# A change to a kernel

A Trainium2 kernel in Tile. Each change is traced through the code before it is run; then its result is given, and at the end why.

## The inputs

From the reference program:

~~~python
D_MODEL = 1024
BATCH = 1
SEQ = 1024
DEPTH = 1
NSA_HEADS = 8
NSA_KV_HEADS = 2
NSA_HEAD_DIM = 64
NSA_GROUP = NSA_HEADS // NSA_KV_HEADS
NSA_WIDTH = NSA_HEADS * NSA_HEAD_DIM
NSA_KV_WIDTH = NSA_KV_HEADS * NSA_HEAD_DIM
CMP_BLOCK = 32
CMP_STRIDE = 16
CMP_HIDDEN = 256
SEL_BLOCK = 64
N_SELECT = 8
WINDOW = 512
QUERY_BLOCK = 64
GDN_HEADS = 4
GDN_HEAD_DIM = 128
GDN_WIDTH = GDN_HEADS * GDN_HEAD_DIM
GDN_CONV = 4
GDN_CHUNK = 64
MIX_WIDTH = NSA_WIDTH + GDN_WIDTH
D_FF = 2816
FFN_CONV = 3
EPS = 1e-6
SPLIT_SIZES = (NSA_WIDTH, 6 * NSA_KV_WIDTH, 3 * NSA_HEADS, 3 * GDN_WIDTH, GDN_WIDTH, GDN_HEADS, GDN_HEADS)
IN_WIDTH = sum(SPLIT_SIZES)
SPLIT_POINTS = tuple(int(v) for v in np.cumsum(SPLIT_SIZES)[:-1])
kernel_name = "hymba_nsa_gdn_convffn"
_drawn_inputs = setup_inputs
def setup_inputs(seed: int = 0) -> dict:
    key = jax.random.key(seed)
    ks = jax.random.split(key, 24)
    L = DEPTH
    f32 = jnp.float32
    nrm = lambda k, shape, scale: jax.random.normal(k, shape, f32) * scale
    dt = jnp.exp(jax.random.uniform(ks[13], (L, GDN_HEADS), f32, np.log(1e-3), np.log(1e-1)))
    return {
        "x": nrm(ks[0], (BATCH, SEQ, D_MODEL), 1.0),
        "norm_mix": 1.0 + nrm(ks[1], (L, D_MODEL), 0.02),
        "w_in": nrm(ks[2], (L, D_MODEL, IN_WIDTH), D_MODEL ** -0.5),
        "cmp_pos_k": nrm(ks[3], (L, CMP_BLOCK, NSA_HEAD_DIM), 0.1),
        "cmp_pos_v": nrm(ks[4], (L, CMP_BLOCK, NSA_HEAD_DIM), 0.1),
        "cmp_k_w1": nrm(ks[5], (L, CMP_BLOCK * NSA_HEAD_DIM, CMP_HIDDEN), (CMP_BLOCK * NSA_HEAD_DIM) ** -0.5),
        "cmp_k_b1": nrm(ks[6], (L, CMP_HIDDEN), 0.01),
        "cmp_k_w2": nrm(ks[7], (L, CMP_HIDDEN, NSA_HEAD_DIM), CMP_HIDDEN ** -0.5),
        "cmp_v_w1": nrm(ks[8], (L, CMP_BLOCK * NSA_HEAD_DIM, CMP_HIDDEN), (CMP_BLOCK * NSA_HEAD_DIM) ** -0.5),
        "cmp_v_b1": nrm(ks[9], (L, CMP_HIDDEN), 0.01),
        "cmp_v_w2": nrm(ks[10], (L, CMP_HIDDEN, NSA_HEAD_DIM), CMP_HIDDEN ** -0.5),
        "nsa_norm": 1.0 + nrm(ks[11], (L, NSA_WIDTH), 0.02),
        "gdn_conv": nrm(ks[12], (L, GDN_CONV, 3 * GDN_WIDTH), GDN_CONV ** -0.5),
        "gdn_a_log": jnp.log(jax.random.uniform(ks[14], (L, GDN_HEADS), f32, 1.0, 16.0)),
        "gdn_dt_bias": dt + jnp.log(-jnp.expm1(-dt)),
        "gdn_norm": 1.0 + nrm(ks[15], (L, GDN_HEAD_DIM), 0.02),
        "w_out": nrm(ks[16], (L, MIX_WIDTH, D_MODEL), MIX_WIDTH ** -0.5),
        "norm_ffn": 1.0 + nrm(ks[17], (L, D_MODEL), 0.02),
        "ffn_up": nrm(ks[18], (L, D_MODEL, 2 * D_FF), D_MODEL ** -0.5),
        "ffn_conv": nrm(ks[19], (L, FFN_CONV, 2 * D_FF), FFN_CONV ** -0.5),
        "ffn_down": nrm(ks[20], (L, D_FF, D_MODEL), D_FF ** -0.5),
        "norm_final": 1.0 + nrm(ks[21], (D_MODEL,), 0.02),
    }
def setup_inputs(seed=0):
    import zlib
    import numpy as np
    out = dict(_drawn_inputs(seed))
    spreads = {}
    factors = {'cmp_pos_k': 2.844,
     'cmp_k_b1': 8.0,
     'cmp_v_b1': 5.808,
     'nsa_norm': 4.494,
     'gdn_norm': 8.0,
     'norm_ffn': 4.633,
     'norm_final': 2.748}
    for name, (base, spread) in spreads.items():
        noise = np.random.default_rng([zlib.crc32(name.encode()), seed]).standard_normal(out[name].shape)
        drawn = base * np.exp(spread * noise) if base else spread * noise
        out[name] = jnp.asarray(drawn.astype(out[name].dtype))
    for name, factor in factors.items():
        out[name] = (out[name] * factor).astype(out[name].dtype)
    return out
~~~

## The kernel

This version passes the check below. Parts that the changes do not touch are left out, as marked.

~~~python
from contextlib import ExitStack
import numpy as np
import concourse.bass as bass
import concourse.tile as tile
from concourse import mybir
from concourse._compat import with_exitstack
F32 = mybir.dt.float32
F32R = mybir.dt.float32r
BF16 = mybir.dt.bfloat16
AF = mybir.ActivationFunctionType
ALU = mybir.AluOpType
AX = mybir.AxisListType
PSUM = bass.MemoryType.PSUM
DRAM = bass.MemoryType.DRAM
P = 128
# ... lines 16 to 21 left out
EPS = 1e-6
NEG = -1.0e30
# ... lines 24 to 72 left out
def interleave(gens, part=None):
    live = [[0, n, g] for g, n in gens]
    while live:
        e = min(live, key=lambda e: (e[0] + 0.5) / e[1])
        e[0] += 1
        if next(e[2], live) is live or (e[2] is part and e[0] >= e[1]):
# ... lines 79 to 84 left out
def split_weight(K, src, n=1024, low=None, pool=None, tags=("wh", "wl"), bufs=None, wr=None):
# ... lines 86 to 90 left out
    nc.scalar.activation(wh, raw, AF.Copy)
# ... lines 92 to 100 left out
def rsqrt_col(K, out, in_, n, scale, bias):
    nc = K.nc
    nc.vector.tensor_scalar(out=out, in0=in_, scalar1=scale, scalar2=bias, op0=ALU.mult, op1=ALU.add)
    nc.gpsimd.tensor_tensor(out=out, in0=out, in1=K.mhalf[:, 0:n], op=ALU.pow)
def norm_transpose(K, tiles, get_tile, put, pool, psum, tag, banks, xtile=None):
    nc = K.nc
    xs = {}
    ps = {}
# ... lines 109 to 132 left out
def norm_one(K, xt, pool, psum, put):
    xn = pool.tile([P, DM], F32, name="nt_xn", tag="nt_xn", bufs=5)
    norm_tile(K, xt, xn, pool)
    for k0 in range(0, NK, 4):
        ps = psum.tile([P, 4, P], F32, name="nt_ps", tag="px")
        for k in range(4):
            K.nc.tensor.transpose(ps[:, k, :], xn[:, (k0 + k) * P:(k0 + k + 1) * P], K.ident)
        for k in range(4):
            put(k0 + k, ps[:, k, :])
def put_parts(K, h, l, ps, g):
    K.nc.scalar.activation(h, ps, AF.Copy, scale=g)
    K.nc.vector.scalar_tensor_tensor(out=l, in0=ps, scalar=g, in1=h.bitcast(F32), op0=ALU.mult, op1=ALU.subtract)
def proj_block(K, w, b):
    wh, wl = w
    ps = K.pp.tile([P, 512], F32, name="proj_ps", tag="proj")
# ... lines 148 to 151 left out
def gdn_gates(K, b, tp, psum):
# ... lines 153 to 156 left out
    nc.scalar.activation(sg, K.G[:, tt, 0:28], AF.Exp, scale=-1.0)
# ... lines 158 to 164 left out
    nc.scalar.activation(y, ax, AF.Exp, scale=-1.0)
# ... lines 166 to 184 left out
    ps = psum.tile([P, 4, 16], F32, name="g_ps", tag="ga", bufs=1)
# ... lines 186 to 196 left out
    ps = K.pg.tile([P, 4, P], F32, name="tr_ps", tag="ga", bufs=1)
# ... lines 198 to 201 left out
    return K.gt.tile([P, P], F32, name="junk", tag="junk")
def gdn_pre(K, p):
# ... lines 204 to 210 left out
    for t in (2 * p, 2 * p + 1):
# ... lines 212 to 223 left out
        for h in range(4):
            nc.vector.tensor_tensor_reduce(out=B[:, h], in0=kk[:, h, 0, :], in1=K.dmask, op0=ALU.mult, op1=ALU.add,
                                           scale=1.0, scalar=EPS, accum_out=sm[:, 0, h:h + 1])
# ... lines 227 to 280 left out
def gdn_solve(K, t, st):
# ... lines 282 to 291 left out
    for c in range(2):
# ... lines 293 to 296 left out
        nc.scalar.activation(qs[64 * c + 32:64 * c + 64], qps[r], AF.Copy)
# ... lines 298 to 311 left out
    nc.scalar.activation(vv, ups, AF.Copy)
    nc.vector.tensor_copy(wq[:, :, 0:64], wps[:, :, 0:64])
    nc.scalar.activation(wq[:, :, 192:256], wps[:, :, 64:128], AF.Copy)
    st.u = vv
def gdn_scan(K, t, st):
# ... lines 317 to 323 left out
    for c in range(2):
# ... lines 325 to 330 left out
        nc.scalar.activation(o[r], m[ro], AF.Copy)
# ... lines 332 to 337 left out
        K.S = S
# ... lines 339 to 342 left out
def gdn_out(K, t, st):
# ... lines 344 to 352 left out
    ps = K.pg.tile([P, 4, P], F32, name="ot_ps", tag="gb", bufs=2)
# ... lines 354 to 360 left out
    nc.scalar.activation(mg[:, :, 0:P], mx, AF.Copy)
    nc.gpsimd.tensor_tensor(out=mg[:, :, P:2 * P], in0=mx, in1=mg[:, :, 0:P].bitcast(F32), op=ALU.subtract)
    nc.sync.dma_start(K.d_mix[t], st.wq)
def seven(K, o, D, T, bank, rows, order, sums):
# ... lines 365 to 368 left out
    def product(ps, a, b, first=True):
# ... lines 370 to 372 left out
    def copy(out, ps):
        nc.scalar.activation(out, ps, AF.Copy)
# ... lines 375 to 391 left out
    copy(fa[:, t1], x)
def pair_sums(K, ra, rb, ss, split):
    nc = K.nc
    def comb(out, x, y, op):
        nc.vector.tensor_tensor(out=out, in0=x, in1=y, op=op)
    a11, a12, a21, a22 = ra[:, 0:512], ra[:, 512:], rb[:, 0:512], rb[:, 512:]
    o1 = split(ra, 0)
    s2, s3 = ss[:, 0:512], ss[:, 512:]
    comb(s3, a11, a21, ALU.subtract)
    comb(a21, a21, a22, ALU.add)
    comb(s2, a21, a11, ALU.subtract)
    o2 = split(ss, 1)
    o3 = split(rb, 2)
    comb(a12, a12, s2, ALU.subtract)
    return (*o1, *o2, *o3, *split(a12, 3))
def both_parts(K, pool, tags, src, eng, n=1024):
    nc = K.nc
    h = pool.tile([P, n], F32R, name="op_h", tag=tags[0], bufs=tags[2])
    nc.scalar.activation(h, src, AF.Copy)
    l = pool.tile([P, n], F32R, name="op_l", tag=tags[1], bufs=tags[2])
    K.last_split = eng.tensor_tensor(out=l, in0=src, in1=h.bitcast(F32), op=ALU.subtract)
    return [(h[:, c:c + 512], l[:, c:c + 512]) for c in range(0, n, 512)]
def conv_tiles(K, T, wp):
    nc, A = K.nc, K.A
    D = [[(K.hH[:, k, t], K.hL[:, k, t]) for k in ks] for ks, t in
         ((range(4), slice(0, 512)), (range(4, 8), slice(0, 512)), (range(4, 8), slice(512, 1024)))]
    with ExitStack() as st:
        rp = st.enter_context(K.tc.tile_pool(name="rows", bufs=1))
        pp = st.enter_context(K.tc.tile_pool(name="pcv", bufs=2, space=PSUM))
        bank = lambda n: pp.tile([P, 512], F32, name="cv_ps", tag=n)
        def load(pool, ct, bufs):
            w = pool.tile([P, DM], F32, name="w_raw", tag="raw", bufs=bufs)
            nc.sync.dma_start(w, A["w_gdn"][ct])
            return w
        def split(src, j):
            if j % 2:
                return both_parts(K, wp, ("oh", "ol", 2), src, nc.vector, 1024 if j == 1 else 512)
            return both_parts(K, K.wp, ("wh", "wl", 2), src, nc.vector if j else nc.gpsimd)
        def prepare(ct):
            ra, rb = load(K.wr, ct, 2), load(wp, ct + 1, 1)
            return pair_sums(K, ra, rb, wp.tile([P, DM], F32, name="ss", tag="ss"), split)
        def convolve(ct, row):
            tap = lambda j: K.vec[:, V_GCONV + ct * 4 + j:V_GCONV + ct * 4 + j + 1]
            acc = rp.tile([P, SEQ], F32, name="cv_acc", tag="cv_acc")
            nc.scalar.activation(acc, row[:, 3:], AF.Copy, scale=tap(3))
            for j in (2, 1, 0):
                nc.vector.scalar_tensor_tensor(out=acc, in0=row[:, j:j + SEQ], scalar=tap(j), in1=acc,
                                               op0=ALU.mult, op1=ALU.add)
            nc.scalar.activation(row[:, 3:], acc, AF.Silu)
            nc.sync.dma_start(K.d_kqv[:, (1, 0, 2)[ct // 4], ct % 4, :], row[:, 3:])
        ops = [prepare(0)]
        for ct in range(0, 12, 2):
            rows = [rp.tile([P, 3 + SEQ], F32, name="row", tag="row", bufs=4) for _ in range(2)]
            for r in rows:
                nc.gpsimd.memset(r[:, 0:3], 0.0)
            seven(K, ops.pop(), D, T, bank, rows, (0, 1), lambda: ops.append(prepare(ct + 2)) if ct < 10 else None)
            for n in range(2):
                convolve(ct + n, rows[n])
def value_block(K, tiles, ws, pool, psum):
    nc = K.nc
    for i in tiles:
        ps = psum.tile([P, 288], F32, name="vg_ps", tag="vg")
        tok = slice(i * P, (i + 1) * P)
        terms = []
        for k in range(NK):
            wh, wl = ws[k // 3]
            s = slice((k % 3) * 288, (k % 3) * 288 + 288)
            terms.append((K.hH[:, k, tok], K.hL[:, k, tok], wh[:, s], wl[:, s]))
        mm3(nc, ps, terms)
        vs = pool.tile([P, 256], F32, name="vs", tag="vs")
        nc.scalar.activation(vs, ps[:, 0:256], AF.Copy)
        nc.sync.dma_start(K.d_v[:, i, :], vs)
        nc.vector.tensor_copy(K.G[:, i, :], ps[:, 256:288])
def value_weights(K, pool, j):
    nc = K.nc
    n = min(3, NK - 3 * j) * 288
    return split_weight(K, K.A["w_vg"][:, j * 864:j * 864 + n], n, nc.gpsimd if j else nc.vector, pool, ("vh", "vl"), 3, pool)
def z_tile(K, h):
    nc = K.nc
    w = split_weight(K, K.A["w_z"][h])
# ... lines 472 to 478 stand in the diff
    K.pp = ctx.enter_context(tc.tile_pool(name="pp", bufs=2, space=PSUM))
    hp = ctx.enter_context(tc.tile_pool(name="hT", bufs=1, side="right"))
    K.hH = hp.tile([P, NK, SEQ], F32R, name="hH")
    K.hL = hp.tile([P, NK, SEQ], F32R, name="hL")
    tmp = ExitStack()
    tp = tmp.enter_context(tc.tile_pool(name="tsum", bufs=1, side="right"))
    b12, t2 = ([tp.tile([P, 512], F32, name=f"{n}{k}") for k in range(4)] for n in ("b12", "t2"))
    def put_late(k, ps):
        g = gain(k)
        put_parts(K, K.hH[:, k, 512:1024], K.hL[:, k, 512:1024], ps, g)
        if k < 4:
            nc.scalar.activation(b12[k], ps, AF.Copy, scale=g)
        else:
            nc.vector.scalar_tensor_tensor(out=t2[k - 4], in0=ps, scalar=g, in1=b12[k - 4], op0=ALU.mult,
                                           op1=ALU.subtract)
    def sums():
        def split(j, k, src, eng):
            h, l = T[j][k]
            nc.scalar.activation(h, src, AF.Copy)
            eng.tensor_tensor(out=l, in0=src, in1=h.bitcast(F32), op=ALU.subtract)
        def add(out, x, k, t, op):
            for y in (K.hH, K.hL):
                nc.vector.tensor_tensor(out=out, in0=x, in1=y[:, k, t].bitcast(F32), op=op)
                x = out
        t0 = slice(0, 512)
        for k in range(4):
            split(2, k, t2[k], nc.vector)
            add(t2[k], t2[k], k, t0, ALU.add)
            add(b12[k], b12[k], k, t0, ALU.subtract)
            split(1, k, t2[k], nc.vector)
            split(0, k, b12[k], nc.gpsimd)
            nc.vector.tensor_tensor(out=t2[k], in0=K.hH[:, 4 + k, t0].bitcast(F32), in1=t2[k], op=ALU.subtract)
            nc.vector.tensor_tensor(out=t2[k], in0=t2[k], in1=K.hL[:, 4 + k, t0].bitcast(F32), op=ALU.add)
            split(3, k, t2[k], nc.gpsimd)
    with ExitStack() as st:
        px = st.enter_context(tc.tile_pool(name="px", bufs=4, space=PSUM))
        pv = st.enter_context(tc.tile_pool(name="pv", bufs=2, space=PSUM))
        xp = st.enter_context(tc.tile_pool(name="xp", bufs=1, side="right"))
        def get_x(i):
            xt = xp.tile([P, DM], F32, name="xt", tag="xt", bufs=4)
            nc.sync.dma_start(xt, A["x"][i * P:(i + 1) * P, :])
            return xt
        vw = st.enter_context(tc.tile_pool(name="vw", bufs=3, side="right"))
        vsp = st.enter_context(tc.tile_pool(name="vs", bufs=2, side="right"))
        xs, ws = [], []
        nc.sync.dma_start(K.ident, A["consts"][:, 0:P])
        for n in "xvwxwwxxc":
            if n == "x":
                xs.append(get_x(len(xs)))
            elif n == "w":
                ws.append(value_weights(K, vw, len(ws)))
            elif n == "v":
                nc.sync.dma_start(K.vec, A["vec"])
            else:
                load_constants(K)
        wt = pv.tile([P, 288], F32, name="warm", tag="vg")
        for _ in range(17):
            nc.tensor.matmul(wt[:, 0:P], K.ones, K.ones, start=True, stop=True)
        gain = lambda k: K.vec[:, V_NMIX + k:V_NMIX + k + 1]
        for i in range(4):
            norm_one(K, xs[i], xp, px, lambda k, ps: put_parts(
                K, K.hH[:, k, i * P:(i + 1) * P], K.hL[:, k, i * P:(i + 1) * P], ps, gain(k)))
            value_block(K, [i], ws, vsp, pv)
        norm_transpose(K, range(4, 8), get_x, put_late, xp, px, "px", 4)
        value_block(K, range(4, 8), ws, vsp, pv)
    pairs = ctx.enter_context(ExitStack())
    mkT = lambda j: pairs.enter_context(tc.tile_pool(name=f"T{j}", bufs=1))
    T = [[tuple(p.tile([P, 512], F32R, name=f"T{n}{j}{k}") for n in "hl") for k in range(4)]
         for j in range(4) for p in [mkT(j)]]
    cw = pairs.enter_context(tc.tile_pool(name="cw", bufs=1))
    with ExitStack() as st:
        K.scr = st.enter_context(tc.tile_pool(name="scz", bufs=2, side="right"))
        gp = st.enter_context(tc.tile_pool(name="gate", bufs=1, side="right"))
        gps = st.enter_context(tc.tile_pool(name="pgate", bufs=1, space=PSUM))
        z_tile(K, 0)
# ... lines 554 to 563 stand in the diff
    with ExitStack() as st:
        K.scr = st.enter_context(tc.tile_pool(name="scr", bufs=2))
        K.pg = st.enter_context(tc.tile_pool(name="pg", bufs=2, space=PSUM))
        K.ps = st.enter_context(tc.tile_pool(name="psc", bufs=1, space=PSUM))
        mk = lambda n, b: st.enter_context(tc.tile_pool(name=n, bufs=b, side="right"))
        K.gw, K.gl, K.gp, K.gs, K.gt, gx = (mk(*a) for a in (("gw", 4), ("gl", 2), ("gp", 4), ("gsm", 1), ("gt", 1),
                                                             ("gx", 1)))
        K.Zx = []
        for i in range(2):
            K.Zx.append(gx.tile([P, 4, P], F32, name=f"Zx{i}"))
        K.zt = gx.tile([P, 4, 32], F32, name="zt")
        K.qs = gx.tile([P, 4, 32], F32, name="qs")
        for tl in K.Zx + [K.qs]:
            nc.gpsimd.memset(tl, 0.0)
        S = K.gt.tile([P, 4, P], F32, name="S", tag="S", bufs=2)
        nc.vector.memset(S, 0.0)
# ... lines 580 to 585 stand in the diff
            for p in range(-2, NT // 2):
                if p + 2 < NT // 2:
                    sts += gdn_pre(K, p + 2)
                    gdn_blocks(K, p + 2)
                for a in pair(p + 1):
                    gdn_scale(*a)
                for a in pair(p + 1):
                    gdn_solve(*a)
                for a in pair(p):
                    gdn_scan(*a)
                for a in pair(p):
                    gdn_out(*a)
        for _ in fill:
            pass
    mk = lambda n, b, **kw: K.lctx.enter_context(tc.tile_pool(name=n, bufs=b, **kw))
    kp, vp, K.aq = mk("ks", 1), mk("vst", 1), mk("aq", 2)
    K.kst = [[kp.tile([P, SEQ], F32R, name=f"kst{w}{g}") for g in range(2)] for w in range(2)]
    for w, g in ((1, 0), (0, 0), (1, 1), (0, 1)):
        nc.sync.dma_start(K.kst[w][g].bitcast(F32), K.d_ks[:, w, g, :])
    K.vst = vp.tile([P, NT, 2, 2, P], F32R, name="vst")
    K.cat = vp.tile([P, C_END - C_WM], F32, name="cat")
    nc.sync.dma_start(K.cat, A["consts"][:, C_WM:])
    K.masks = vp.tile([P, 2, P], BF16, name="masks")
    for n, src in enumerate((K.ident, K.cat[:, 512:640])):
        nc.gpsimd.tensor_copy(K.masks[:, n], src)
    vr = ctx.enter_context(tc.tile_pool(name="vraw", bufs=4, side="right"))
    for j in range(4):
        raw = vr.tile([P, 2, 2, 2, 64], F32, name="v_raw", tag="v_raw")
        nc.sync.dma_start(raw.rearrange("p t b g d -> p t (b g d)"), K.d_v[:, 2 * j:2 * j + 2, :])
        d = slice(2 * j, 2 * j + 2)
        nc.scalar.activation(K.vst[:, d, :, :, 0:64], raw, AF.Copy)
        nc.gpsimd.tensor_tensor(out=K.vst[:, d, :, :, 64:128], in0=raw, in1=K.vst[:, d, :, :, 0:64].bitcast(F32),
                                op=ALU.subtract)
    K.q0 = [query_parts(K, i) for i in ORDER[:2]]
# ... lines 620 to 627 stand in the diff
        yield
def evac_q(K, c):
    nc = K.nc
    w = split_weight(K, K.A["w_q"][c])
    for b in range(2):
        ps = proj_block(K, w, b)
        qh = K.scr.tile([P, 512], F32R, name="q_h", tag="cv_th")
        nc.scalar.activation(qh, ps, AF.Copy, scale=0.125)
        ql = K.scr.tile([P, 512], F32R, name="q_l", tag="cv_acc")
        nc.vector.scalar_tensor_tensor(out=ql, in0=ps, scalar=0.125, in1=qh.bitcast(F32), op0=ALU.mult, op1=ALU.subtract)
        for n, q in enumerate((qh, ql)):
            nc.sync.dma_start(K.d_q[:, c, 4 * b:4 * b + 4, n, :], q.bitcast(F32).rearrange("p (t i) -> p t i", i=P))
def evac_k(K, which):
    nc = K.nc
    w = split_weight(K, K.A["w_ks"][which])
    for b in range(2):
        ps = proj_block(K, w, b)
        for g in range(2):
            ks = K.scr.tile([P, 512], F32R, name="k_hl", tag="cv_th")
            src = ps[64 * g:64 * g + 64, :]
            nc.scalar.activation(ks[0:64], src, AF.Copy)
            nc.vector.tensor_tensor(out=ks[64:128], in0=src, in1=ks[0:64].bitcast(F32), op=ALU.subtract)
            nc.sync.dma_start(K.d_ks[:, which, g, b * 512:(b + 1) * 512], ks.bitcast(F32))
def compress(K, which, pool):
    nc, A = K.nc, K.A
    w = split_weight(K, A["w_kc"][which])
    T = pool.tile([P, 8, 130], F32, name="cmp_T", tag="cmp_T", bufs=1)
    for b in range(2):
        ps = proj_block(K, w, b)
        for h in range(2):
            v = ps[64 * h:64 * h + 64, :].rearrange("p (n m r) -> p r m n", m=8, r=2)
            for r in range(2):
                o = T[64 * r:64 * r + 64, :, 64 * h + 32 * b:64 * h + 32 * b + 32]
                if r == 0:
                    nc.scalar.activation(o, v[:, r], AF.Copy)
                else:
                    nc.vector.tensor_copy(o, v[:, r])
    pos = K.vec[:, V_POS + 16 * which:V_POS + 16 * which + 16]
    nc.gpsimd.tensor_copy(T[:, :, 128:130], pos.rearrange("p (m r) -> p m r", r=2))
    x = pool.tile([P, 2, P], F32, name="cmp_x", tag="cmp_x", bufs=1)
    bias = pool.tile([P, 2], F32, name="cmp_b", tag="cmp_b", bufs=1)
    th = pool.tile([P, 2, P], F32, name="cmp_t", tag="cmp_t", bufs=1)
    for j in range(2):
        yield
        hp = K.pp.tile([P, 129], F32, name="cmp_ps", tag="proj")
        for o in range(2):
            w1 = K.wr.tile([P, 8, P], F32, name="w1_raw", tag="raw")
            nc.sync.dma_start(w1, A["w1"][which, j, :, o])
            for m in range(8):
                nc.tensor.matmul(hp, w1[:, m, :], T[:, m, o:o + 129], start=(o + m == 0), stop=(o + m == 8))
        xj, tj = x[:, j, :], th[:, j, :]
        b1 = K.vec[:, V_B1 + 2 * which + j:V_B1 + 2 * which + j + 1]
        nc.vector.tensor_tensor(out=bias[:, j:j + 1], in0=hp[:, 128:129], in1=b1, op=ALU.add)
        nc.vector.tensor_scalar(out=xj, in0=hp[:, 0:128], scalar1=bias[:, j:j + 1], scalar2=None, op0=ALU.add)
        nc.scalar.activation(tj, xj, AF.Square)
        nc.vector.tensor_scalar(out=tj, in0=tj, scalar1=0.044715, scalar2=1.0, op0=ALU.mult, op1=ALU.add)
        nc.vector.tensor_tensor(out=tj, in0=tj, in1=xj, op=ALU.mult)
        nc.scalar.activation(tj, tj, AF.Tanh, scale=0.7978845608028654)
        nc.vector.scalar_tensor_tensor(out=xj, in0=tj, scalar=1.0, in1=xj, op0=ALU.add, op1=ALU.mult)
    w2 = pool.tile([P, 2, 64], F32, name="w2", tag="w2", bufs=1)
    nc.sync.dma_start(w2, A["w2"][which])
    if which == 0:
        kp = K.pp.tile([64, P], F32, name="kc_ps", tag="proj")
        for j in range(2):
            nc.tensor.matmul(kp, w2[:, j, :], x[:, j, :], start=(j == 0), stop=(j == 1))
        for h in range(2):
            src = kp[:, 64 * h:64 * h + 64]
            nc.scalar.activation(K.kc[0:64, h], src, AF.Copy, scale=0.5)
            nc.vector.scalar_tensor_tensor(out=K.kc[64:128, h], in0=src, scalar=0.5, in1=K.kc[0:64, h].bitcast(F32),
                                           op0=ALU.mult, op1=ALU.subtract)
    else:
        for h in range(2):
            vp = K.pp.tile([64, 64], F32, name="vc_ps", tag="proj")
            for j in range(2):
                nc.tensor.matmul(vp, x[:, j, 64 * h:64 * h + 64], w2[:, j, :], start=(j == 0), stop=(j == 1))
            for d in (slice(0, 64), slice(64, 128)):
                nc.scalar.activation(K.vc[d, h, 0:64], vp, AF.Copy, scale=0.5)
                nc.vector.scalar_tensor_tensor(out=K.vc[d, h, 64:128], in0=vp, scalar=0.5,
                                               in1=K.vc[0:64, h, 0:64].bitcast(F32), op0=ALU.mult, op1=ALU.subtract)
def query_parts(K, i):
    q = K.aq.tile([P, 2, 4, 2, P], F32R, name="qT", tag="qT")
    for par in range(2):
        for half in range(2):
            K.nc.sync.dma_start(q[64 * half:64 * half + 64, par].bitcast(F32), K.d_q[64 * par:64 * par + 64, :, i])
    return q
def select(K, i, g, q, U):
# ... lines 714 to 728 left out
    for h in range(4):
        nm = nmax[:, 0, h:h + 1]
        nc.vector.tensor_tensor_reduce(out=pc[:, h, :], in0=sc[:, h, :], in1=cmask, op0=ALU.add, op1=ALU.min,
                                       scale=-1.0, scalar=-NEG, accum_out=nm)
        nc.scalar.activation(pc[:, h, :], pc[:, h, :], AF.Exp, scale=-1.0, bias=nm, accum_out=sums[:, 0, h:h + 1])
# ... lines 734 to 737 left out
    scale = lambda eng, f: eng.tensor_tensor(out=pc, in0=pc, in1=bc(f, 2, 64), op=ALU.mult)
    if i < 4:
        nc.vector.tensor_tensor(out=fac[:, 0, :], in0=fac[:, 0, :], in1=gates[:, 0, :], op=ALU.mult)
        scale(nc.vector, fac[:, 0, :])
    else:
        scale(nc.vector, fac[:, 0, :])
# ... lines 744 to 766 left out
        scale(nc.gpsimd, gates[:, 0, :])
    U.pc = pc
    yield
def scores(K, i, g, U):
# ... lines 771 to 774 left out
    def branch(which, lo, hi, h, parts):
# ... lines 776 to 784 left out
        c0 = lo
        nch = (n + 511) // 512
        step = (n // P + nch - 1) // nch * P if not which else 512
        while c0 < hi:
            c1 = min(hi, c0 + step)
            ps = K.p_s.tile([P, c1 - c0], F32, name="s_ps", tag="s")
            ks = K.kst[0 if which else 1][g]
            nc.tensor.matmul(ps, qH(h), ks[:, c0:c1], start=True, stop=False)
            diag = which and i >= 4 and c1 == hi
            nc.tensor.matmul(ps, qL(h), ks[:, c0:c1], start=False, stop=True)
            if diag:
                nc.tensor.matmul(ps[:, c1 - c0 - P:], K.masks[:, 0], K.masks[:, 1], start=False, stop=True,
                                 skip_group_check=True)
            for (a, b, m) in parts:
                a, b = max(a, c0), min(b, c1)
                if a >= b:
                    continue
                o, ii, mm = p[:, a - lo:b - lo], ps[:, a - c0:b - c0], m(a, b)
# ... lines 803 to 805 left out
                nc.vector.tensor_tensor_reduce(out=o, in0=ii, in1=mm, op0=ALU.add, op1=ALU.min, scale=-1.0,
                                               scalar=(-NEG if first else nm), accum_out=nm)
                first = False
            c0 = c1
        nc.scalar.activation(p, p, AF.Exp, scale=-1.0, bias=nm, accum_out=sums[:, 2 - which, h:h + 1])
# ... lines 811 to 835 left out
def values(K, i, g, U):
# ... lines 837 to 844 left out
    for n, (src, v, kk) in enumerate(jobs):
# ... lines 846 to 849 left out
        nc.scalar.activation(ph[0:kk], pt[0:kk], AF.Copy)
# ... lines 851 to 860 left out
    if i < 4:
        lo_ = K.apl.tile([64, 4, P], F32, name="po_s", tag="po_s", bufs=1)
        nc.scalar.activation(lo_, po[64:128], AF.Copy)
# ... lines 864 to 868 left out
    for j in range(2):
        nc.scalar.activation(hh[:, j], po[64 * j:64 * j + 64], AF.Copy)
# ... lines 871 to 873 left out
def nsa_norm(K, i, o):
# ... lines 875 to 880 left out
    ps = K.p_s.tile([P, 1], F32, name="nrm_ps", tag="s")
# ... lines 882 to 888 left out
    nc.tensor.matmul(rp, K.ones, dg, start=True, stop=True)
    rs = K.an.tile([P, P], F32, name="rs", tag="rs")
    nc.scalar.activation(rs, rp, AF.Copy)
# ... lines 892 to 913 left out
def out_nsa(K):
    nc = K.nc
    for i in ORDER[:EARLY]:
        tok = slice(i * P, (i + 1) * P)
        mh = K.og.tile([P, 4, 2 * P], F32R, name="mg", tag="mg", bufs=2)
        nc.scalar.activation(mh[:, :, 0:P], K.mix[:, :, tok], AF.Copy)
# ... lines 920 to 930 left out
def phase_attend(K, ctx):
# ... lines 932 to 939 left out
    qs = list(K.q0)
# ... lines 941 to 970 left out
def phase_out(K):
    nc, tc, A = K.nc, K.tc, K.A
    with ExitStack() as st:
# ... lines 974 to 977 left out
        for b, tiles in HALVES:
            for i in tiles:
# ... lines 980 to 986 left out
                cast = nc.scalar.activation(mh, K.mix[:, :, tok], AF.Copy)
# ... lines 988 to 1007 left out
def norm_second(K):
    nc, tc = K.nc, K.tc
    K.T = [None] * 4
    for j in (1, 2, 0, 3):
        h3 = K.late_pools.enter_context(tc.tile_pool(name=f"h3{j}", bufs=1))
        K.T[j] = [tuple(h3.tile([P, 512], F32R, name=f"t{n}{j}{k}") for n in "hl") for k in range(4)]
    K.us = K.late_pools.enter_context(tc.tile_pool(name="us", bufs=4, side="right"))
    st = ExitStack()
    sp = st.enter_context(tc.tile_pool(name="sums", bufs=1, side="right"))
    px = st.enter_context(tc.tile_pool(name="pn3", bufs=4, space=PSUM))
    b12, s1 = [None] * 4, [None] * 4
    scr = lambda n, bufs: sp.tile([P, 512], F32, name=n, tag=n, bufs=bufs)
    def split(j, k, src):
        h, l = K.T[j][k]
        nc.scalar.activation(h, src, AF.Copy)
        (nc.vector if j == 1 else nc.gpsimd).tensor_tensor(out=l, in0=src, in1=h.bitcast(F32), op=ALU.subtract)
# ... lines 1024 to 1026 left out
    def put(k, ps):
        g = K.vec[:, V_NFFN + k:V_NFFN + k + 1]
        if k < 4:
            put_parts(K, *K.T[3][k], ps, g)
            b12[k] = scr("b12", 4)
            nc.scalar.activation(b12[k], ps, AF.Copy, scale=g)
# ... lines 1033 to 1035 left out
        s2 = s1[k] = scr("s1", 4)
        nc.vector.scalar_tensor_tensor(out=s2, in0=ps, scalar=g, in1=b12[k], op0=ALU.mult, op1=ALU.subtract)
    norm_transpose(K, HALVES[1][1], lambda j: K.x1[j], put, K.fw, px, "px", 4, lambda j: row_tile(K, 4 + j))
    def late():
        for k in range(4):
            split(2, k, s1[k])
            add(b12[k], b12[k], 0, k, ALU.subtract, ALU.subtract)
            split(0, k, b12[k])
            add(s1[k], s1[k], 0, k, ALU.add, ALU.add)
            split(1, k, s1[k])
        st.close()
    def late3(gps):
        for k in range(4):
# ... lines 1049 to 1053 left out
            with tc.issue_after(gps.ins):
                split(3, k, w)
    K.late, K.late3 = late, late3
# ... lines 1057 to 1063 left out
def phase_up(K, ctx):
    nc, tc, A = K.nc, K.tc, K.A
    fw, fp = K.fw, K.fp
    t0, t1 = (slice(2 + 512 * b, 514 + 512 * b) for b, _ in HALVES)
# ... lines 1068 to 1071 left out
    def split(src, eng, n=1024):
        return both_parts(K, K.us, ("oh", "ol", 4), src, eng, n)
    D, T = K.D, K.T
    def product(ps, a, b, first=True):
# ... lines 1076 to 1079 left out
    def copy(out, ps):
        nc.scalar.activation(out, ps, AF.Copy)
# ... lines 1082 to 1086 left out
    def plain(f):
        rg, ru = load(K.wr, A["w_up"][f]), load(K.wr, A["w_up"][NFF + f])
        fg, fu = rows()
        with tc.issue_after(K.gate.ins):
            o = split(rg, nc.gpsimd) + split(ru, nc.gpsimd)
# ... lines 1092 to 1103 left out
    def prepare(f):
        rg, ru = load(K.wr, A["w_up"][f]), load(K.fw2, A["w_up"][NFF + f])
        ss = K.fw2.tile([P, DM], F32, name="ss", tag="ss", bufs=1)
        return pair_sums(K, rg, ru, ss, lambda src, j: split(src, nc.vector if j else nc.gpsimd, 512 if j == 3 else 1024))
    def convolve(f, fg, fu):
        ga = row_tile(K, 0)
        acc = row_tile(K, 7)
        for ct, raw, a in ((f, fg, ga), (NFF + f, fu, acc)):
            tap = lambda j: K.vec[:, V_FCONV + ct * 3 + j:V_FCONV + ct * 3 + j + 1]
            nc.scalar.activation(a, raw[:, 2:], AF.Copy, scale=tap(2))
# ... lines 1114 to 1116 left out
            if a is ga:
                nc.scalar.activation(a, a, AF.Silu)
# ... lines 1119 to 1148 left out
def phase_down(K, ctx, out):
# ... lines 1150 to 1155 left out
    b11, b21, b12, b22 = quarters = [{} for _ in range(4)]
    sizes = [(q, js) for q in range(4) for js in pairs]
    sizes.insert(8, sizes.pop(11))
    for n, (q, js) in enumerate(sizes):
        if n in (0, 4, 9, 13, 17):
            bp = mk(f"db{n}")
        quarters[q][js.start] = bp.tile([P, js.stop - js.start, 512], F32, name=f"b{q}_{js.start}")
# ... lines 1163 to 1172 left out
    def parts(n, b, js):
        m = js.stop - js.start
        raw = K.wr.tile([P, 2, 512], F32, name="a_raw", tag="raw")[:, 0:m]
        K.raw_load = nc.sync.dma_start(raw, K.d_a[n][:, js])
# ... lines 1177 to 1179 left out
        nc.scalar.activation(ah, raw, AF.Copy)
        nc.gpsimd.tensor_tensor(out=al, in0=raw, in1=ah.bitcast(F32), op=ALU.subtract)
        nc.scalar.activation(bh, b[js.start], AF.Copy)
# ... lines 1183 to 1194 left out
    def product(n, b, ps, first, before=None):
# ... lines 1196 to 1266 left out
    K.wr = ctx.enter_context(tc.tile_pool(name="wr", bufs=2, side="right"))
    ep = ctx.enter_context(tc.tile_pool(name="early", bufs=1, side="right"))
    cp = K.lctx.enter_context(tc.tile_pool(name="const", bufs=1))
    K.cst = cp.tile([P, C_WM - P], F32, name="cst")
    K.vec = fp.tile([P, V_END], F32, name="vec")
    K.hv = cp.tile([P, 8], F32, name="hv")
    K.ident = ep.tile([P, P], F32, name="ident")
    K.gmask = K.cst[:, C_GM - P:C_GM - P + 64]
    K.dmask = K.cst[:, C_DM - P:C_DM - P + 64]
    K.zinit = K.cst[:, C_ZI - P:C_ZI - P + 256].rearrange("p (a i) -> p a i", a=8)
    K.mhalf = fp.tile([P, 8], F32, name="mhalf")
    nc.vector.memset(K.mhalf, -0.5)
    K.phalf = cp.tile([P, 8], F32, name="phalf")
    nc.vector.memset(K.phalf, 0.5)
    K.G = cp.tile([P, NT, 32], F32, name="G")
    K.sig = cp.tile([P, NT, 28], F32, name="sig")
    for n in ("g", "eg", "egd"):
        setattr(K, n, cp.tile([P, 32], F32, name=n))
    K.kc = cp.tile([P, 2, 64], F32R, name="kc")
    K.vc = cp.tile([P, 2, P], F32R, name="vc")
    K.ones = ep.tile([P, P], F32, name="ones")
    nc.vector.memset(K.ones, 1.0)
    K.egl = cp.tile([P, 2, 32], F32, name="egl")
    dp = ctx.enter_context(tc.tile_pool(name="dram", bufs=1, space=DRAM))
    K.d_kqv = dp.tile([P, 3, 4, SEQ], F32, name="d_kqv")
    K.d_q = dp.tile([P, 4, NT, 2, P], F32, name="d_q")
    K.d_z_act = dp.tile([P, 4, SEQ], F32, name="d_z_act")
    K.d_mix = dp.tile([NT, P, 4, 2 * P], F32, name="d_mix")
    K.d_x1 = dp.tile([NT, P, DM], F32, name="d_x1")
    K.d_a = [dp.tile([P, NFF // 2, 512], F32, name=f"d_a{i}") for i in range(7)]
    K.d_ks = dp.tile([P, 2, 2, SEQ], F32, name="d_ks")
    K.d_v = dp.tile([P, NT, 256], F32, name="d_v")
    K.d_eg = dp.tile([32, P], F32, name="d_eg")
    K.d_blk = [dp.tile([2, 4, 4, 32, 32], F32, name=f"d_blk{i}") for i in range(2)]
    K.d_z = [dp.tile([2, 4, 4, 32, 32], F32, name=f"d_z{i}") for i in range(2)]
@with_exitstack
def tile_hymba(ctx: ExitStack, tc: tile.TileContext, A, out):
    K = Ctx()
    K.nc, K.tc, K.A = tc.nc, tc, A
# ... lines 1306 to 1316 left out
        K.late_pools = ctx.enter_context(ExitStack())
        mk = lambda n: K.late_pools.enter_context(tc.tile_pool(name=n, bufs=1))
        h2, K.fw = [mk(f"h2{j}") for j in range(3)], mk("fw")
        K.x1 = [None] * NT
        K.D = [[(h2[j].tile([P, 512], F32R, name=f"dh{j}{k}"), h2[j].tile([P, 512], F32R, name=f"dl{j}{k}"))
                for k in range(4)] for j in range(3)]
        phase_out(K)
    K.up_psum = ctx.enter_context(ExitStack())
    K.fp = K.up_psum.enter_context(tc.tile_pool(name="fup", bufs=1, space=PSUM))
# ... lines 1326 to 1329 left out
def lay_out(inp):
# ... lines 1331 to 1334 left out
    cols = lambda c0, n: w[:, :, c0:c0 + n]
    tiles = lambda c0, n: np.stack([cols(c0 + i * P, P).reshape(P, NK * P) for i in range(n)])
# ... lines 1337 to 1380 left out
~~~

## The check

Each version is built for the chip and then run in the instruction-level simulator with its race detector on. The run must end, and the outputs must be finite and agree with the reference within bounds. A version can fail by a data race, a semaphore race, a deadlock, NaN or inf, wrong values, a read of memory that it has not written, or a refusal by the build. The simulator fills memory that was never written with NaN and refuses most reads of bytes that still belong to an earlier tile. Tile gives a tile its slot at its first write; tiles of one tag take their slots in the order in which the code first writes them, while other ready work may be reordered; a deadlock over slots is found when the kernel is built. The race detector takes semaphore waits and drains, with what follows from them, as order. Queue order serves between TensorE's matmuls and transposes, except in the row-tile case below; on another engine it does not order a compute instruction's write after an earlier compute instruction's read, whatever the distance. It also counts as data races, when nothing orders them, two engines on one PSUM bank and 32-partition quadrant, reads included; two matmuls from different row tiles of one tiling mode into one bank and quadrant; and two Pool instructions in which different Q7 cores both read or both write the same 16 partitions, the cores being counted from each operand's start partition. A wait on an engine's compute instruction covers its earlier compute instructions. Most reads of SBUF or PSUM bytes last written under another tensor's name are refused, padding included.

## Change 1, to the kernel above

~~~diff
--- before.py
+++ after.py
@@ -472,7 +472,13 @@
     for b in range(2):
         ps = proj_block(K, w, b)
         th = K.scr.tile([P, 512], F32, name="z_th", tag="cv_th")
-        nc.scalar.activation(th, ps, AF.Silu)
+        if h < 2:
+            nc.scalar.activation(th, ps, AF.Silu)
+        else:
+            half = K.scr.tile([P, 512], F32, name="z_x", tag="cv_acc")
+            nc.scalar.activation(half, ps, AF.Copy, scale=0.5)
+            nc.scalar.activation(th, ps, AF.Tanh, scale=0.5)
+            nc.vector.scalar_tensor_tensor(out=th, in0=th, scalar=1.0, in1=half, op0=ALU.add, op1=ALU.mult)
         nc.sync.dma_start(K.d_z_act[:, h, b * 512:(b + 1) * 512], th)
 def phase_in(K, ctx):
     nc, tc, A = K.nc, K.tc, K.A
@@ -554,10 +560,7 @@
         for b in range(2):
             gdn_gates(K, b, gp, gps)
         sums()
-        for w in range(2):
-            evac_k(K, w)
-        for h in range(1, 4):
-            z_tile(K, h)
+        z_tile(K, 1)
     tmp.close()
     conv_tiles(K, T, cw)
     pairs.close()
@@ -580,6 +583,8 @@
         K.S = S
         cp = mk("cmp", 1)
         fill = interlaced(K, cp)
+        for _ in range(2):
+            next(fill)
         with tc.high_priority(offset=1200):
             sts = []
             pair = lambda p: [(K, t, sts[t]) for t in (2 * p, 2 * p + 1) if 0 <= t < NT]
@@ -620,8 +625,12 @@
     K.wo = out_weights(K, 0)
 def interlaced(K, pool):
     blocks = [compress(K, which, pool) for which in range(2)]
-    for step in "q0 c0 q1 c0 c0 q2 c1 q3 c1 c1".split():
-        if step[0] == "q":
+    for step in "z2 z3 k0 c0 q0 c0 c0 k1 q1 c1 q2 c1 c1 q3".split():
+        if step[0] == "z":
+            z_tile(K, int(step[1]))
+        elif step[0] == "k":
+            evac_k(K, int(step[1]))
+        elif step[0] == "q":
             evac_q(K, int(step[1]))
         else:
             next(blocks[int(step[1])], None)
~~~

### Trace

1. The hunks, in order.
- Hunk 1, `z_tile`: for h = 2, 3 the `Silu` becomes a scaled `Copy` of `ps` into a new tile `z_x` (`K.scr`, tag `cv_acc`, [128, 512] fp32), a `Tanh` of `ps` into `th` (tag `cv_th`) and a VectorE `scalar_tensor_tensor` in place on `th`. PSUM tag `proj` of `K.pp`.
- Hunk 2: `evac_k` 0, 1 and `z_tile` 2, 3 leave the `scz` block; `z_tile(K, 1)` stays.
- Hunk 3: two `next(fill)` calls stand before the `high_priority` block.
- Hunk 4: `interlaced` gains z2, z3, k0, k1 and a new order. It touches `scr`, `proj`, `raw`, `wh`, `wl`, `d_z_act`, `d_ks`, `d_q`.

2. Do the new z lines give the same value? silu(x) = x·sigmoid(x) and sigmoid(x) = (1 + tanh(x/2))/2. `half` holds 0.5x, `th` holds tanh(0.5x), and `(th + 1.0) * half` is 0.5x(1 + tanh(x/2)), which is silu(x). For x = 2: tanh(1) = 0.7616, times 1 after adding 1, gives 1.7616, and 2·sigmoid(2) = 1.7616. The Trainium skill, page "ScalarE: Activation LUTs", gives tanh a budget of 4 ULP. For x = −10, 1 + tanh(−5) is about 9e-5 with an absolute error near 2.4e-7, times 5 about 1e-6 in the output, which is small beside values of order 1.

3. Are the operands legal? ScalarE reads fp32 PSUM and writes fp32 SBUF in both activations, with an immediate scale. The VectorE instruction has two SBUF inputs, `th` and `half`, both [128, 512] from partition 0, so they start in the same quadrant. Its output overlaps `in0` exactly, element for element.

4. Does a second engine meet ScalarE on the `proj` bank? The two added reads of `ps` are neighbours on ScalarE, one engine. VectorE touches only `th` and `half` in SBUF. The next matmul group into that slot belongs to a new tile, which gets the slot after the release of `ps`, and the release follows both reads.

5. Who writes `half` and `th` before they are read? `nc.scalar.activation(half, ps, AF.Copy, scale=0.5)` writes all 512 columns on 128 partitions under the name `z_x`; the `Tanh` writes all of `th`. The VectorE read depends on both, and `dma_start(K.d_z_act[...], th)` depends on the VectorE write. Tile draws these edges from the traced accesses.

6. Slots of `scr` (`bufs=2`), by trip.
- z2: b = 0 takes `cv_acc` slot 0 and `cv_th` slot 0; b = 1 takes slot 1 of each.
- z3: b = 0 waits for z2 b = 0, whose `half` is last read by the VectorE instruction and whose `th` by the store. Neither reader needs a later tile.
- k0: four `k_hl` tiles on `cv_th`, each freed by its own `dma_start` to `d_ks`. One `ps` is held across g = 0, 1 while those slots turn over, and the stores need no PSUM slot.
- q3, the last: `q_h` and `q_l`, freed by their stores.
All are 2 KiB a partition, and `evac_q` already sizes both tags of `scr` at that, so the pool does not grow. `scz` loses work only; `cv_acc` is not needed there, since h = 0, 1 take the `Silu` branch. No cycle of slot waits forms.

7. Is `d_z_act` written before it is read, in trace order? The `yield` closes each loop trip of `interlaced`, after the step's work. The first `next(fill)` runs z2 and the second runs z3, both before `with tc.high_priority(offset=1200):`. h = 0 and 1 were stored in the `scz` block. So all four h rows, columns 0 to 1023, are traced as written before any `gdn_*` call. The reader of `d_z_act` is in lines left out. Any reader traced from the GDN loop onward comes after the writes, which is the purpose that `for _ in range(2): next(fill)` serves.

8. Can priority turn that dependency into a deadlock? GDN work is favoured, and its loads of `d_z_act` wait for the z2 and z3 stores. Those need `K.wr`, `K.wp`, `K.pp` and `K.scr` slots. The GDN pools are `gw`, `gl`, `gp`, `gsm`, `gt`, `gx`, `pg`, `psc`; the printed GDN lines use `K.pg` and `K.gt`. z2 and z3 are traced first, so on any shared tag they are first written ahead of later tiles and wait for no slot from the GDN loop.

9. Are the inputs of the moved work alive? `proj_block` allocates from `K.pp`, entered on `ctx`, and `hH`, `hL` live in `hp`, also on `ctx`. `tmp.close()` and `pairs.close()` close other pools. `K.wr` is on the outer `ctx`. The creation of `K.wp` and the body of `split_weight` are left out; the call `split_weight(K, K.A["w_ks"][which])` has the same default pools as the one in `evac_q`, traced in this scope. `K.scr` is rebound to `scr` at the head of the block, before `fill` is advanced, so the moved calls take tiles from the open pool.

10. `d_ks`. k0 and k1 run in `for _ in fill: pass`, inside the block. `evac_k` writes `[:, which, g, b*512:(b+1)*512]` for which, g, b in {0, 1}, the whole [128, 2, 2, 1024] tensor. The reads `dma_start(K.kst[w][g].bitcast(F32), K.d_ks[:, w, g, :])` are traced after the block ends, so each follows its two stores. `d_q` is complete at q3, before `query_parts`.

11. Do both `compress` generators finish? Each yields at j = 0 and j = 1, so three advances are needed: projection, j = 0, then j = 1 with the tail. The list holds c0 at positions 4, 6, 7 and c1 at 10, 12, 13, three each; the third ends the generator and `next(..., None)` absorbs that. `cmp_T`, `cmp_x`, `cmp_b`, `cmp_t` have one slot, and compress 0 is wholly traced before compress 1 first writes `T`. Across a yield compress holds no `proj`, `raw` or weight tile, so q0 between the first and second c0 finds its slots.

12. What goes with the removed block? The `evac_k` and z tiles of `scz` carried only their own edges. `conv_tiles` now starts after z1; its `wh`, `wl` and `raw` tiles wait for the release of earlier tiles of those tags, and its reads of `T` depend on `sums()`, unchanged. PSUM use in either block is no larger, as `proj` existed in both.

13. Weighing. The arithmetic is an identity, the new tile fits an existing tag, slot turnover has no cycle, and every DRAM read follows its writes in the trace. The riskiest new access is the GDN read of `d_z_act` rows 2 and 3, closed by `for _ in range(2): next(fill)`. The remaining doubt lies in the unprinted reader and in the scheduler's new order. The forecast is a pass.

Verdict before the run: it passes the check (chance of passing: 85 in 100).

### Result

The version passed the check.

## Why change 1 passed

A near version produced NaN or inf:

~~~text
NonfiniteError: d_z_act_89 has 32768 nan elements, 50%
~~~

From that version to this one:

~~~diff
--- before.py
+++ after.py
@@ -584,4 +584,6 @@
         cp = mk("cmp", 1)
         fill = interlaced(K, cp)
+        for _ in range(2):
+            next(fill)
         with tc.high_priority(offset=1200):
             sts = []
~~~

The weak place is the DRAM tile `d_z_act`. The change moves `z_tile(K, 2)` and `z_tile(K, 3)` into the generator `interlaced`, whose body is traced only when it is advanced. The deciding rule comes from the code and from how Tile tracks dependencies: a read is ordered after the writes traced before it, and a write traced later does not feed it. Without an early advance, `fill` runs at `for _ in fill: pass`, after the GDN loop, so a GDN load of `d_z_act` is traced ahead of the stores of rows 2 and 3.

The lines `for _ in range(2): next(fill)` run steps `z2` and `z3`, each ending at the `yield`, before `with tc.high_priority(offset=1200):`. The stores of all four rows are then traced before any call of the GDN loop.

The near version lacks only those two lines, and its message names `d_z_act` with 32768 NaN elements, 50%. The whole access is thus 65536 elements, which equals 128 partitions × 4 rows × 128 tokens, likely one token tile loaded in the GDN loop; the reader is not printed. Half of it matches rows 2 and 3, still holding the simulator's NaN fill. Before the change all four `z_tile` calls were traced in the `scz` block, which protected that read. Behaviour on a chip: not run.

The trace in hindsight. Step 7 decided it: the two `next(fill)` calls trace z2 and z3 ahead of the GDN loop, and the near version's NaN in `d_z_act` confirms this was the real risk. Step 7 is false in the words "before any `gdn_*` call": `gdn_gates` is traced in the `scz` block, ahead of z1, z2 and z3, so the claim holds only for the calls of the GDN loop. Step 7 rested on the left-out reader of `d_z_act`, step 8 on the left-out GDN bodies, step 9 on the left-out `split_weight` and creation of `K.wp`. The pass settles those doubts for the build and the simulator: no slot deadlock under the new order, the weight pools are open in the `scr` block, and the tanh form of silu stays within bounds.

To carry over. When a producer of a DRAM tile is moved into a generator, count the `next` calls and check that every store that a load is to read from is traced before that load, since Tile orders a read only after the writes traced ahead of it.
